# A change to a kernel

A Trainium2 kernel in raw Bass. Each change is traced through the code before it is run; then its result is given, and at the end why.

## The inputs

From the reference program:

~~~python
D_MODEL = 1024
BATCH = 1
SEQ = 256
DEPTH = 2
GRID_W = 64
CTX_LEN = 256
ATT_HEADS = 8
ATT_KV_HEADS = 2
ATT_HEAD_DIM = 64
ATT_GROUP = ATT_HEADS // ATT_KV_HEADS
WINDOW = 128
ATT_BLOCK = 128
ATT_SPAN = ATT_BLOCK + 2 * WINDOW
ROPE_THETA = 10000.0
ML_HEADS = 4
ML_QK_DIM = 64
ML_V_DIM = 128
ML_CHUNK = 64
ML_CONV = 5
GATE_CAP = 15.0
ATT_WIDTH = ATT_HEADS * ATT_HEAD_DIM
ATT_KV_WIDTH = ATT_KV_HEADS * ATT_HEAD_DIM
ML_QK_WIDTH = ML_HEADS * ML_QK_DIM
ML_WIDTH = ML_HEADS * ML_V_DIM
ML_GATES = 4 * ML_HEADS
MIX_WIDTH = ATT_WIDTH + ML_WIDTH
SPLIT_SIZES = (ATT_WIDTH, ATT_KV_WIDTH, ATT_KV_WIDTH, ML_QK_WIDTH, ML_QK_WIDTH, ML_WIDTH, ML_WIDTH, ML_GATES)
IN_WIDTH = ATT_WIDTH + 2 * ATT_KV_WIDTH + 2 * ML_QK_WIDTH + 2 * ML_WIDTH + ML_GATES
FFN_DIM = 2816
N_EXPERTS = 8
TOP_K = 2
EPS = 1e-6
HEAD_DIM = 64
N_MIX_HEADS = D_MODEL // HEAD_DIM
CONV_WIDTH = D_MODEL // 4
CONV_GROUPS = CONV_WIDTH // HEAD_DIM
RET_HEADS = (N_MIX_HEADS - CONV_GROUPS) // 2
def setup_inputs(seed=0):
    out = dict(first_inputs(seed))
    for name, value in second_inputs(seed + 1).items():
        if name != "x":
            out[name + "_2"] = value
    return out
def setup_inputs(seed=0):
    import zlib
    import numpy as np
    out = dict(_drawn_inputs(seed))
    spreads = {}
    factors = {'norm1_g': 3.488,
     'norm2_g': 3.143,
     'conv_b': 7.092,
     'attn_sink': 8.0,
     'g_att': 5.706,
     'g_ml': 7.583,
     'b_router': 8.0,
     'rel_bias_2': 5.198}
    for name, (base, spread) in spreads.items():
        noise = np.random.default_rng([zlib.crc32(name.encode()), seed]).standard_normal(out[name].shape)
        drawn = base * np.exp(spread * noise) if base else spread * noise
        out[name] = jnp.asarray(drawn.astype(out[name].dtype))
    for name, factor in factors.items():
        out[name] = (out[name] * factor).astype(out[name].dtype)
    return out
~~~

## The kernel

This version passes the check below. Parts that the changes do not touch are left out, as marked.

~~~python
import math
import numpy as np
import concourse.bass as bass
from concourse import mybir
from contextlib import ExitStack
F32 = mybir.dt.float32
BF16 = mybir.dt.bfloat16
ALU = mybir.AluOpType
ACT = mybir.ActivationFunctionType
AX = mybir.AxisListType
RING = 7
SLOT = 2048
FF = 2816
NF = FF // 128
NEG = -1.0e30
EPS = 1e-6
LN_EPS = 1e-5
ALPHA = (2.0 * 2) ** 0.25
def param_layout():
    names = []
    for l in range(2):
        names += [(f"n1g{l}", 8), (f"n2g{l}", 8), (f"bmod{l}", 48), (f"cw{l}", 20), (f"cb{l}", 4),
                  (f"bg{l}", 1), (f"sink{l}", 8), (f"gatt{l}", 4), (f"gml{l}", 4)]
        names += [(f"cw2{l}", 6), (f"l1g{l}", 8), (f"l1b{l}", 8), (f"l2g{l}", 8), (f"l2b{l}", 8),
                  (f"fcw{l}", NF * 3)]
    names += [("cond", 16), ("br", 8), ("fg", 8), ("rel", 6), ("wr", 64)]
    at, out = 0, {}
    for n, w in names:
        out[n] = (at, w)
        at += w
    return out, at
def const_layout():
    names = [("I", 128), ("M1024", 128), ("M512", 128), ("M128", 128), ("M64", 128), ("R1", 128),
             ("SW", 128), ("R2", 128), ("cos1", 256), ("sin1", 256), ("cos2", 256), ("sin2", 256),
             ("sel", 16), ("eh", 512), ("den", 16), ("mf", 128), ("mb", 128), ("dec", 1536),
             ("oh", 384), ("cm", 256), ("pref", 8), ("e8", 1024)]
    at, out = 0, {}
    for n, w in names:
        out[n] = (at, w)
        at += w
    return out, at
def constants():
    lay, n = const_layout()
    C = np.zeros((128, n), np.float32)
    def put(name, a):
        o, w = lay[name]
        C[:a.shape[0], o:o + w] = a.reshape(a.shape[0], w)
    p = np.arange(128)
    put("I", np.eye(128, dtype=np.float32))
    put("M1024", np.full((128, 128), 1 / 1024))
    put("M512", np.full((128, 128), 1 / 512))
    put("M128", np.full((128, 128), 1 / 128))
    put("M64", np.where(p[:, None] // 64 == p[None] // 64, 1 / 64, 0))
    def rot(half):
        R = np.zeros((128, 128))
        for m in range(128):
            if m % (2 * half) < half:
                R[m + half, m] = -1
            else:
                R[m - half, m] = 1
        return R
    put("R1", rot(16))
    put("R2", rot(32))
    put("SW", np.eye(128)[(p + 64) % 128])
    t = np.arange(256)
    inv1 = np.float32(10000.0) ** (-np.arange(16, dtype=np.float32) / np.float32(16))
    row = (t // 64).astype(np.float32)
    col = (t % 64).astype(np.float32)
    inv2 = np.float32(10000.0) ** (-np.arange(0, 64, 2, dtype=np.float32) / np.float32(64))
    a1 = np.zeros((128, 256), np.float32)
    a2 = np.zeros((128, 256), np.float32)
    for q in range(128):
        d = q % 64
# ... lines 74 to 78 left out
    put("sin2", np.sin(a2))
    sel = np.zeros((16, 4, 4))
    for g in range(4):
        for h in range(4):
            sel[4 * g + h, g, h] = 15.0
    put("sel", sel)
    eh = np.zeros((4, 4, 128))
    den = np.zeros((128, 4, 4))
    for h in range(4):
        eh[h, h] = 1
        den[:, h, h] = 1
    put("eh", eh)
    put("den", den)
    put("mf", np.where(p[:, None] > p[None], NEG, 0))
    put("mb", np.where(p[:, None] < p[None], NEG, 0))
    dec = np.zeros((128, 6, 256))
    diff = t[None] - p[:, None]
    for h in range(6):
        g = np.log(np.float32(1.0 - 2.0 ** (-5.0 - h)))
        dec[:, h] = np.where(diff >= 0, np.exp(np.maximum(diff, 0) * g), 0)
    put("dec", dec)
    oh = np.zeros((32, 384))
    for j in range(384):
        n = 255 - j
        if n < 0:
            continue
        if n < 16:
            b = n
        else:
            b = min(16 + int(np.float32(np.log(np.float32(n / 16))) / np.float32(math.log(8.0)) * 16), 31)
        oh[b, j] = 1
    put("oh", oh)
    k = np.arange(256)
    put("cm", np.where(k[None] - 128 > p[:, None], NEG, 0))
    put("pref", np.broadcast_to(8.0 - np.arange(8), (128, 8)))
    e8 = np.zeros((8, 8, 128))
    for e in range(8):
        e8[e, e] = 1
    put("e8", e8)
    B = np.zeros((128, 384), np.float32)
    B[:, :128] = np.eye(128)
    B[:, 128:256] = np.where(p[None] > p[:, None], NEG, 0)
    B[:, 256:384] = np.where(p[None] < p[:, None], NEG, 0)
    return C, B
class Op:
    def __init__(self, fn, after, sem=None, val=0):
        self.fn, self.sem, self.val = fn, sem, val
        self.after = []
        self.marked = False
        self.dma = sem is not None
        self.wait(*after)
    def wait(self, *after):
        for a in after:
            if isinstance(a, (list, tuple)):
                self.wait(*a)
            elif a is not None:
                a.marked = True
                self.after.append(a)
class Queue:
    def __init__(self, sem):
        self.sem, self.ops, self.pending = sem, [], []
    def do(self, fn, *after):
        op = Op(fn, after)
        op.wait(*self.pending)
        self.pending = []
        self.ops.append(op)
        return op
    def dma(self, fn, sem, val, *after):
        op = Op(fn, after, sem, val)
        op.wait(*self.pending)
        self.pending = []
        self.ops.append(op)
        return op
    def number(self):
        n = 0
        for op in self.ops:
            if op.marked and not op.dma:
                n += 1
                op.sem, op.val = self.sem, n
    def emit(self, e):
        seen = {}
        for op in self.ops:
            need = {}
            for a in op.after:
                k = id(a.sem)
                if a.val > need.get(k, (None, 0))[1]:
                    need[k] = (a.sem, a.val)
            for k, (s, v) in need.items():
                if seen.get(k, 0) < v:
                    seen[k] = v
                    e.wait_ge(s, v)
            ins = op.fn(e)
            if op.dma:
                ins.then_inc(op.sem, 16)
            elif op.marked:
                ins.then_inc(op.sem, 1)
class Slot:
    def __init__(self, n):
        self.n, self.used, self.load, self.last = n, 0, None, None
class Seg:
    def __init__(self, slot, off, w):
        self.slot, self.off, self.w = slot, off, w
class Program:
    pass
def record():
    return []
def build(nc, np_cols, nc_cols, finish_plan):
# ... lines 186 to 188 left out
    with ctx:
        def sb(name, cols, dt=F32):
            return ctx.enter_context(nc.sbuf_tensor(name, [128, cols], dt))
        def sem(name):
            return ctx.enter_context(nc.semaphore(name))
        PE, DV, AC, GP, SP = (Queue(sem(f"s_{x}")) for x in ("pe", "dve", "act", "pool", "sp"))
        s_ring = [sem(f"s_ring{i}") for i in range(RING)]
        s_par, s_out = sem("s_par"), sem("s_out")
        x_in = nc.dram_tensor("in_x", [128, 8 * 512], F32, kind="ExternalInput").ap()
        p_in = nc.dram_tensor("in_p", [128, np_cols], F32, kind="ExternalInput").ap()
        c_in = nc.dram_tensor("in_c", [128, nc_cols], F32, kind="ExternalInput").ap()
        b_in = nc.dram_tensor("in_b", [128, 384], F32, kind="ExternalInput").ap()
        out_d = nc.dram_tensor("out_y", [128, 8 * 256], F32, kind="ExternalOutput").ap()
        scratch = nc.dram_tensor("bias_scratch", [6, 128, 384], F32, kind="Internal").ap()
        ring = sb("ring", RING * SLOT)
        PR = sb("params", np_cols)
        CS = sb("consts", nc_cols)
        CB = sb("constb", 384, BF16)
        XT = sb("XT", 8 * 512)
        HT = sb("HT", 8 * 512)
        BIAS = sb("BIAS", 6 * 256)
        MOD = sb("MOD", 96)
        MS = sb("MS", 32)
        small = sb("small", 256)
        arena = sb("arena", 18800)
        banks = [ctx.enter_context(nc.psum_tensor(f"bank{i}", [128, 512], F32)) for i in range(8)]
        players, _ = param_layout()
        clay, _ = const_layout()
        def par(name, i=0, w=1, rows=128):
            o = players[name][0] + i
            return PR[0:rows, o:o + w]
        def con(name, i=0, w=None, rows=128):
            o, full = clay[name]
            w = full if w is None else w
            return CS[0:rows, o + i:o + i + w]
        def view(t, off, *dims):
            n = 1
            for d in dims:
                n *= d
            a = t[:, off:off + n]
            if len(dims) == 1:
                return a
            names = "abcd"[:len(dims)]
            return a.rearrange(f"p ({' '.join(names)}) -> p {' '.join(names)}",
                               **{names[i]: dims[i] for i in range(len(dims))})
        X = view(XT, 0, 8, 512)
        H = view(HT, 0, 8, 512)
        def seg(key, idx, r0, c0, w):
            if not stream or stream[-1].used + w > SLOT:
                s = Slot(len(stream))
                n = s.n
                dst = ring[:, (n % RING) * SLOT:(n % RING + 1) * SLOT]
                s.load = Op(lambda e, n=n, dst=dst: e.dma_start(dst, W["w"][n]), (),
                            s_ring[n % RING], 16 * (n // RING + 1))
                stream.append(s)
            s = stream[-1]
            g = Seg(s, s.used, w)
            plan.append((key, idx, r0, c0, w, s.n, s.used))
            s.used += w
            return g
        def wap(g, c=0, w=None):
            w = g.w if w is None else w
            o = (g.slot.n % RING) * SLOT + g.off + c
            return ring[:, o:o + w]
        W = {}
        free = [(b, []) for b in range(8)]
        def take():
            b, toks = free.pop(0)
            PE.pending += toks
            return b
        def give(b, *toks):
            free.append((b, list(toks)))
        def mm(out, lhsT, rhs, start, stop, *after, segs=()):
            op = PE.do(lambda e: e.matmul(out, lhsT, rhs, start=start, stop=stop,
                                          skip_group_check=True), *after)
            for g in segs:
                op.wait(g.slot.load)
                g.slot.last = op
            return op
        def tr(out, in_, *after):
            return PE.do(lambda e: e.transpose(out, in_, con("I")), *after)
        def act(out, in_, func, *after, bias=0.0, scale=1.0, accum=None):
            if accum is None:
                return AC.do(lambda e: e.activation(out, in_, func, bias=bias, scale=scale), *after)
            return AC.do(lambda e: e.activation(out, in_, func, bias=bias, scale=scale, accum_out=accum),
                         *after)
        def copy(q, out, in_, *after):
            if q is AC:
                return AC.do(lambda e: e.copy(out, in_), *after)
            return q.do(lambda e: e.tensor_copy(out, in_), *after)
        def tt(out, a, b, op, *after, q=None):
            return (q or DV).do(lambda e: e.tensor_tensor(out, a, b, op), *after)
        def ts(out, a, s1, s2, op0, op1, *after, q=None):
            if s2 is None:
                return (q or DV).do(lambda e: e.tensor_scalar(out, a, s1, None, op0), *after)
            return (q or DV).do(lambda e: e.tensor_scalar(out, a, s1, s2, op0, op1), *after)
        def stt(out, a, s, b, op0, op1, *after):
            return DV.do(lambda e: e.scalar_tensor_tensor(out=out, in0=a, scalar=s, in1=b, op0=op0,
                                                          op1=op1), *after)
        def recip(out, a, *after):
            return DV.do(lambda e: e.reciprocal(out, a), *after)
        def barrier():
            last = [q.ops[-1] for q in (PE, DV, AC, GP) if q.ops]
            for q in (PE, DV, AC, GP):
                q.pending += last
        par_n = [0]
        def load(dst, src, q=None):
            par_n[0] += 16
            return (q or AC).dma(lambda e: e.dma_start(dst, src), s_par, par_n[0])
        loads = [load(PR[:, :], p_in), load(XT[:, :], x_in), load(CS[:, :], c_in)]
        bstage = view(arena, 0, 384)
        loads.append(load(bstage, b_in))
        for q in (PE, DV, AC, GP):
            q.pending += loads
# ... lines 303 to 306 left out
        BI = view(BIAS, 0, 6, 256)
        oh = con("oh", rows=32)
# ... lines 309 to 320 left out
        cm = con("cm")
# ... lines 322 to 340 left out
        def mod_gain(l, name, chunk, *after):
            md = view(MOD, 0, 48, 2)
            ms = view(MS, 0 if name == "n1g" else 16, 8, 2)
            g = par(f"{name}{l}", 0, 8)
            return stt(ms, md[:, 8 * chunk:8 * chunk + 8, :], 1.0,
                       g.unsqueeze(2).to_broadcast([128, 8, 2]), ALU.add, ALU.mult, *after)
        SQ = view(arena, 17264, 2, 512)
        RS = view(arena, 18288, 512)
        sq_free = [None, None]
        def stats(src, nblk, n, mat, eps, *after):
            b = take()
            for k in range(nblk):
                s = act(SQ[:, k % 2, 0:n], src(k), ACT.Square, sq_free[k % 2], *after)
                m = mm(banks[b][:, 0:n], mat, SQ[:, k % 2, 0:n], k == 0, k == nblk - 1, s)
                sq_free[k % 2] = m
            r = RS[:, 0:n]
            o = ts(r, banks[b][:, 0:n], eps, None, ALU.add, None, m)
            give(b, o)
            o = recip(r, r, o)
            return act(r, r, ACT.Sqrt, o)
        def adaln(name, shift, t0, *after):
# ... lines 362 to 375 left out
            return out
        def gemm(key, idx, c0, rhs, n, nk=8, M=128, after=None):
            b = take()
            for k in range(nk):
                g = seg(key, idx, 128 * k, c0, M)
                op = mm(banks[b][0:M, 0:n], wap(g), rhs(k), k == 0, k == nk - 1,
                        after[k] if after else None, segs=[g])
            return b, op
        def gemm_tok(key, idx, c0, w, lhs, toks, after=None):
            gs = [seg(key, idx, 128 * k, c0, w) for k in range(8)]
            for tb in toks:
                b = take()
                for k in range(8):
                    op = mm(banks[b][:, 0:w], lhs(k, tb), wap(gs[k]), k == 0, k == 7,
                            after[k] if after else None, segs=[gs[k]])
                yield tb, b, op
# ... lines 392 to 412 left out
        for l in range(2):
# ... lines 414 to 420 left out
            Q = view(arena, 0, 4, 512)
            KZ = view(arena, 2048, 4, 512)
            V_A = view(arena, 4096, 4, 128)
            OM = view(arena, 4608, 4, 512)
            QM = view(arena, 6656, 2, 512)
            KMZ = view(arena, 7680, 4, 512)
            V_M = view(arena, 9728, 4, 512)
            CP = view(arena, 11776, 4, 520)
            GR = view(arena, 13856, 512)
            TMP = view(arena, 14368, 2, 512)
# ... lines 431 to 434 left out
            tmp_free = [None, None]
            def rope(dst, src_ready, q_ap, i, R, cos, sin, w=256):
                b = take()
                m = mm(banks[b][:, 0:w], con(R), q_ap, True, True, src_ready)
                a = tt(TMP[:, i % 2, 0:w], banks[b][:, 0:w], con(sin), ALU.mult, m, tmp_free[i % 2])
                give(b, a)
                c = tt(dst, q_ap, con(cos), ALU.mult, a)
                d = tt(dst, dst, TMP[:, i % 2, 0:w], ALU.add, c)
                tmp_free[i % 2] = d
                return d
# ... lines 445 to 451 left out
            KA = TMP
            b, op = gemm("w_in", (l,), 512, lambda k: H[:, k, :], 512, after=ht)
            KF = view(arena, 15392, 512)
            KSW = view(arena, 15904, 512)
# ... lines 456 to 533 left out
            AT = H
            PB = view(arena, 11776, 2, 512)
            PT = view(arena, 14368, 2, 4, 256)
# ... lines 537 to 541 left out
            def scores(i):
                h, c, qb = tiles[i]
                nk = 512 if c else 256
                b = take()
                q0 = 256 * c + 128 * qb
                j = 2 * (h // 4) + h % 2
                op = mm(banks[b][:, 0:nk], Q[:, h // 2, q0:q0 + 128], KZ[:, j, 0:nk], True, not c)
                if c:
                    lo = 384 if qb == 0 else 256
                    op = mm(banks[b][:, lo:lo + 128], IB, WM0 if qb == 0 else WM1, False, True)
                score_of[i] = (b, op)
            obank = {}
            scores(0)
            for i, (h, c, qb) in enumerate(tiles):
# ... lines 556 to 559 left out
                P = PB[:, i % 2, 0:128 * nkb]
# ... lines 561 to 585 left out
            ROW = view(arena, 0, 2, 512)
            LF = view(arena, 1024, 2, 512)
            BC = view(arena, 2048, 2, 512)
            MX = view(arena, 3072, 2, 512)
            MLN = view(arena, 11776, 2, 4, 512)[:, :, :, :]
            WD = view(arena, 15872, 2, 512)
            SWD = [view(arena, 0, 2048)]
# ... lines 593 to 607 left out
            def scan(out, a, c, init, o0, o1, *after):
                return DV.do(lambda e: e.tensor_tensor_scan(out, a, c, init, o0, o1), *after)
# ... lines 610 to 629 left out
            UC = small[:, 128:160]
            uc = copy(DV, UC, banks[b][:, 0:32], m)
            give(b, uc)
            MR = view(arena, 4096, 2, 512)
# ... lines 634 to 650 left out
            NUM = MLN
            NB = [view(arena, 4096, 512), view(arena, 5120 - 512 + 0, 512)]
            WT = view(arena, 15872, 2, 512)
            ST = view(arena, 4608 - 4608, 1)
            SWT = view(arena, 5120 - 5120, 1)
            wt_free = [None, None]
            SWR = view(HT, 2048, 4, 512)
# ... lines 658 to 746 left out
            def residual(b, op, m, chunk, lo):
                toks = []
                for c, (u_, v_) in ((0, (256, 512)), (1, (0, 256))):
                    if u_ < lo:
                        continue
                    toks.append(stt(X[:, m, u_:v_], banks[b][:, u_ - lo:v_ - lo],
                                    md[:, 8 * chunk + m, c:c + 1], X[:, m, u_:v_], ALU.mult, ALU.add, op))
                give(b, toks)
                return toks
# ... lines 756 to 759 left out
            barrier()
            ht = adaln("n2g", 3, t0)
            if l == 0:
                G = view(arena, 0, NF, 512)
                AS = view(arena, 11264, 2, 512)
                as_free = [None, None]
                gt = []
                for m in range(NF):
                    ba, oa = gemm("ffn_w1", (0,), 128 * m, lambda k: H[:, k, :], 512, after=ht)
                    bb, ob_ = gemm("ffn_w3", (0,), 128 * m, lambda k: H[:, k, :], 512)
                    s = act(AS[:, m % 2, :], banks[ba][:, :], ACT.Silu, oa, as_free[m % 2])
                    give(ba, s)
                    o = tt(G[:, m, :], AS[:, m % 2, :], banks[bb][:, :], ALU.mult, s, ob_)
                    give(bb, o)
                    as_free[m % 2] = o
                    gt.append(o)
                for m in range(8):
                    b, op = gemm("ffn_w2", (0,), 128 * m, lambda k: G[:, k, :], 512, nk=NF, after=gt)
                    residual(b, op, m, 5, 0)
            else:
                LG = view(small, 0, 2, 8)
                b = take()
                wr = view(PR, players["wr"][0], 8, 8)
                for tb in range(2):
                    for k in range(8):
                        m = mm(banks[b][:, 8 * tb:8 * tb + 8], H[:, k, 256 + 128 * tb:384 + 128 * tb],
                               wr[:, k, :], k == 0, k == 7, ht[k])
                bro = par("br", 0, 8).unsqueeze(1).to_broadcast([128, 2, 8])
                o = tt(LG, banks[b][:, 0:16].rearrange("p (t e) -> p t e", e=8), bro, ALU.add, m)
                give(b, o)
                rt = view(small, 16, 13, 2, 8)
                pref = con("pref").unsqueeze(1).to_broadcast([128, 2, 8])
                def top(src, oneh, val, tmp, *after):
                    o = DV.do(lambda e: e.tensor_reduce(val[:, :, 0:1], src, AX.X, ALU.max), *after)
                    o = tt(tmp, src, val[:, :, 0:1].to_broadcast([128, 2, 8]), ALU.is_equal, o)
                    o = tt(tmp, tmp, pref, ALU.mult, o)
                    o2 = DV.do(lambda e: e.tensor_reduce(val[:, :, 1:2], tmp, AX.X, ALU.max), o)
                    return tt(oneh, tmp, val[:, :, 1:2].to_broadcast([128, 2, 8]), ALU.is_equal, o2)
                oh1, oh2, v1, v2, tm, l2 = (rt[:, i] for i in range(6))
                o1 = top(LG, oh1, v1, tm, o)
                o = stt(l2, oh1, -3.0e38, LG, ALU.mult, ALU.add, o1)
                o2 = top(l2, oh2, v2, tm, o)
                wv = rt[:, 6]
                o = tt(wv[:, :, 0:1], v2[:, :, 0:1], v1[:, :, 0:1], ALU.subtract, o2)
                o = act(wv[:, :, 1:2], wv[:, :, 0:1], ACT.Exp, o)
                o = ts(wv[:, :, 2:3], wv[:, :, 1:2], 1.0, None, ALU.add, None, o)
                o = recip(wv[:, :, 3:4], wv[:, :, 2:3], o)
                o = tt(wv[:, :, 4:5], wv[:, :, 1:2], wv[:, :, 3:4], ALU.mult, o)
                o = tt(oh1, oh1, wv[:, :, 3:4].to_broadcast([128, 2, 8]), ALU.mult, o)
                o = tt(oh2, oh2, wv[:, :, 4:5].to_broadcast([128, 2, 8]), ALU.mult, o)
                cw = rt[:, 7]
                o = tt(cw, oh1, oh2, ALU.add, o)
                CR = view(arena, 13000, 256)
                CE = view(arena, 13312, 8, 256)
                zr = GP.do(lambda e: e.memset(CR, 0.0))
                b = take()
                for tb in range(2):
                    m = mm(banks[b][0:8, 128 * tb:128 * tb + 128], cw[:, tb, :], con("I"), True, True, o)
                cr = copy(DV, CR[0:8, :], banks[b][0:8, 0:256], m, zr)
                give(b, cr)
                for e_ in range(8):
                    b = take()
                    m = mm(banks[b][:, 0:256], con("e8", 128 * e_, 128), CR, True, True, cr)
                    ce = copy(AC, CE[:, e_, :], banks[b][:, 0:256], m)
                    give(b, ce)
                G = view(arena, 0, 2, NF, 256)
                AS = view(arena, 11264, 2, 512)
                as_free = [None, None]
                g_free = [None, None]
                yb = [take() for _ in range(4)]
                n = 0
                for e_ in range(8):
                    gt = []
                    for m in range(NF):
                        ba = take()
                        for key, c0 in (("exp_w1", 0), ("exp_w3", 256)):
                            for k in range(8):
                                g = seg(key, (0, e_), 128 * k, 128 * m, 128)
                                op = mm(banks[ba][:, c0:c0 + 256], wap(g), H[:, k, 256:512],
                                        k == 0, k == 7, ht[k], segs=[g])
                        a_ = AS[:, n % 2, 0:256]
                        s = act(a_, banks[ba][:, 0:256], ACT.Silu, op, as_free[n % 2])
                        t_ = AS[:, n % 2, 256:512]
                        o = tt(t_, a_, banks[ba][:, 256:512], ALU.mult, s)
                        give(ba, o)
                        gg = G[:, e_ % 2, m, :]
                        o = tt(gg, t_, CE[:, e_, :], ALU.mult, o, ce, g_free[e_ % 2])
                        as_free[n % 2] = o
                        gt.append(o)
                        n += 1
                    for m in range(8):
                        dst = banks[yb[m // 2]][:, 256 * (m % 2):256 * (m % 2) + 256]
                        for k in range(NF):
                            g = seg("exp_w2", (0, e_), 128 * k, 128 * m, 128)
                            op = mm(dst, wap(g), G[:, e_ % 2, k, :],
                                    e_ == 0 and k == 0 and m % 2 == 0, e_ == 7 and k == NF - 1,
                                    gt[k], segs=[g])
                    g_free[e_ % 2] = op
                for m in range(8):
                    o = stt(X[:, m, xs], banks[yb[m // 2]][:, 256 * (m % 2):256 * (m % 2) + 256],
                            md[:, 40 + m, 0:1], X[:, m, xs], ALU.mult, ALU.add, op)
                    if m % 2:
                        give(yb[m // 2], o)
            barrier()
        xs = slice(256, 512)
        r = stats(lambda k: X[:, k, xs], 8, 256, con("M1024"), EPS)
        for k in range(8):
            stt(X[:, k, xs], X[:, k, xs], par("fg", k), RS[:, 0:256], ALU.mult, ALU.mult, r)
        barrier()
        def layer_norm(gname, bname):
            b = take()
            for k in range(8):
                m = mm(banks[b][:, 0:256], con("M1024"), X[:, k, xs], k == 0, k == 7)
            mu = SQ[:, 1, 256:512]
            c = copy(DV, mu, banks[b][:, 0:256], m)
            give(b, c)
            sub = [tt(X[:, k, xs], X[:, k, xs], mu, ALU.subtract, c) for k in range(8)]
            b = take()
            for k in range(8):
                s = act(H[:, k, 0:256], X[:, k, xs], ACT.Square, sub[k])
                m = mm(banks[b][:, 0:256], con("M1024"), H[:, k, 0:256], k == 0, k == 7, s)
            r = RS[:, 0:256]
            o = ts(r, banks[b][:, 0:256], LN_EPS, None, ALU.add, None, m)
            give(b, o)
            o = recip(r, r, o)
            o = act(r, r, ACT.Sqrt, o)
            for k in range(8):
                o2 = stt(X[:, k, xs], X[:, k, xs], par(gname, k), r, ALU.mult, ALU.mult, o)
                act(X[:, k, xs], X[:, k, xs], ACT.Identity, o2, bias=par(bname, k))
            barrier()
        for l in range(2):
            RQ = view(arena, 0, 3, 256)
            RK = view(arena, 768, 6, 256)
            RV = view(arena, 2304, 2, 384)
            RG = view(arena, 3072, 3, 256)
            MQ = view(arena, 3840, 3, 256)
            MK = view(arena, 4608, 6, 256)
            MV = view(arena, 6144, 2, 384)
            CBb = view(arena, 6912, 2, 256)
            CC = view(arena, 7424, 2, 256)
            ZC = view(arena, 7936, 2, 260)
            TMP = view(arena, 8456, 2, 256)
            RO = view(arena, 8968, 3, 256)
            PB = view(arena, 9736, 2, 256)
            PT = view(arena, 10248, 2, 2, 256)
            SWR = view(arena, 11272, 4, 256)
            MM_ = view(arena, 12296, 2, 256)
            TK = view(arena, 12808, 3, 256)
            z1 = GP.do(lambda e: e.memset(arena[:, 768:2304], 0.0))
            z2 = GP.do(lambda e: e.memset(arena[:, 4608:6144], 0.0))
            z3 = GP.do(lambda e: e.memset(arena[:, 7936:8456], 0.0))
# ... lines 911 to 913 left out
            tmp_free = [None, None]
            def rotary(dst, q_ap, ready, i):
                b = take()
                m = mm(banks[b][:, 0:256], con("R2"), q_ap, True, True, ready)
                a = tt(TMP[:, i % 2, :], banks[b][:, 0:256], con("sin2"), ALU.mult, m, tmp_free[i % 2])
                give(b, a)
                c = tt(q_ap, q_ap, con("cos2"), ALU.mult, a)
                toks = []
                for d_, r0, r1 in dst:
                    toks.append(tt(d_, q_ap[r0:r1, :], TMP[r0:r1, i % 2, :], ALU.add, c))
                tmp_free[i % 2] = toks
                return toks
# ... lines 926 to 983 left out
            CAT = view(HT, 0, 8, 256)
# ... lines 985 to 1020 left out
            SS = view(arena, 13600, 2, 256)
# ... lines 1022 to 1025 left out
            def scores2(i):
                h, qb = tiles[i]
                nk = 128 * (qb + 1)
                b = take()
                op = mm(banks[b][:, 0:nk], MQ[:, h // 2, 128 * qb:128 * qb + 128], MK[:, h, 0:nk], True, True)
                sc[i] = (b, op)
            scores2(0)
            for i, (h, qb) in enumerate(tiles):
# ... lines 1034 to 1037 left out
                S_ = SS[:, i % 2, 0:nk]
# ... lines 1039 to 1070 left out
            G = view(arena, 0, NF, 256)
            AP_ = view(arena, 5632, 2, 258)
            AC_ = view(arena, 6148, 2, 256)
            zp = GP.do(lambda e: e.memset(arena[:, 5632:6148], 0.0))
            ap_free = [None, None]
            ac_free = [None, None]
            gt = []
            for m_ in range(NF):
                b = take()
                for c0, f0 in ((0, 0), (256, FF)):
                    for k in range(8):
                        g = seg("w_up_2", (l,), 128 * k, f0 + 128 * m_, 128)
                        op = mm(banks[b][:, c0:c0 + 256], wap(g), X[:, k, xs], k == 0, k == 7, segs=[g])
                i = m_ % 2
                c = copy(AC, AP_[:, i, 2:258], banks[b][:, 0:256], op, zp, ap_free[i])
                y = AC_[:, i, :]
                o = ts(y, AP_[:, i, 0:256], par(f"fcw{l}", 3 * m_), None, ALU.mult, None, c, ac_free[i])
                for j in range(1, 3):
                    o = stt(y, AP_[:, i, j:j + 256], par(f"fcw{l}", 3 * m_ + j), y, ALU.mult, ALU.add, o)
                ap_free[i] = o
                s = act(y, y, ACT.Gelu, o)
                o = tt(G[:, m_, :], y, banks[b][:, 256:512], ALU.mult, s)
                give(b, o)
                ac_free[i] = o
                gt.append(o)
            for m_ in range(8):
                b, op = gemm("w_down_2", (l,), 128 * m_, lambda k: G[:, k, :], 256, nk=NF, after=gt)
                o = stt(X[:, m_, xs], X[:, m_, xs], ALPHA, banks[b][:, 0:256], ALU.mult, ALU.add, op)
                give(b, o)
            barrier()
            layer_norm(f"l2g{l}", f"l2b{l}")
        out_v = out_d.rearrange("p (k t) -> p k t", k=8)
        AC.dma(lambda e: e.dma_start(out_v, X[:, :, xs]), s_out, 16)
        stored = AC.ops[-1]
        nslots = len(stream)
        W["w"] = nc.dram_tensor("in_w", [nslots, 128, SLOT], F32, kind="ExternalInput").ap()
        for s in stream:
            if s.n >= RING:
                s.load.wait(stream[s.n - RING].last)
            SP.ops.append(s.load)
        for q in (PE, DV, AC, GP, SP):
            q.number()
        block = ctx.enter_context(nc.Block())
        @block.sync
        def _(e):
            SP.emit(e)
        @block.tensor
        def _(e):
            PE.emit(e)
        @block.vector
        def _(e):
            DV.emit(e)
        @block.scalar
        def _(e):
            AC.emit(e)
            e.wait_ge(s_out, 16)
        @block.gpsimd
        def _(e):
            GP.emit(e)
    return plan, nslots
def pack_params(I):
    lay, n = param_layout()
    P = np.zeros((128, n), np.float32)
    def put(name, a):
        o, w = lay[name]
        P[:a.shape[0], o:o + w] = a.reshape(a.shape[0], w)
    def cols(v):
        return np.asarray(v).reshape(-1, 128).T
    def cols_k(v):
        v = np.asarray(v)
        return v.reshape(v.shape[0], -1, 128).transpose(2, 1, 0).reshape(128, -1)
    for l in range(2):
        put(f"n1g{l}", cols(I["norm1_g"][l]))
        put(f"n2g{l}", cols(I["norm2_g"][l]))
        put(f"bmod{l}", cols(I["b_mod"][l]))
        put(f"cw{l}", cols_k(I["conv_w"][l]))
        put(f"cb{l}", cols(I["conv_b"][l]))
        put(f"bg{l}", I["b_gates"][l].reshape(16, 1))
        put(f"sink{l}", np.broadcast_to(I["attn_sink"][l], (128, 8)))
        put(f"gatt{l}", cols(I["g_att"][l]))
        put(f"gml{l}", cols(I["g_ml"][l]))
# ... lines 1152 to 1157 left out
    put("cond", np.stack([cols(I["c"][0]), cols(I["c_ctx"])], axis=2))
    put("br", np.broadcast_to(I["b_router"][0], (128, 8)))
    put("fg", cols(I["final_g"]))
    put("rel", I["rel_bias_2"])
    put("wr", I["w_router"][0].reshape(8, 128, 8).transpose(1, 0, 2))
    return P
def kernel(**inputs):
    import concourse.bacc as _bacc
    from concourse.bass_utils import run_bass_kernel_spmd as _run
    I = {k: np.ascontiguousarray(v) for k, v in inputs.items()}
# ... lines 1168 to 1170 left out
    for key, idx, r0, c0, w, n, off in plan:
# ... lines 1172 to 1175 left out
    C, B = constants()
# ... lines 1177 to 1181 left out
~~~

## The check

Each version is built for the chip and then run in the instruction-level simulator with its race detector on. The run must end, and the outputs must be finite and agree with the reference within bounds. A version can fail by a data race, a semaphore race, a deadlock, NaN or inf, wrong values, a read of memory that it has not written, or a refusal by the build. The simulator fills memory that was never written with NaN and refuses most reads of bytes that still belong to an earlier tile.

## Change 1, to the kernel above

~~~diff
--- before.py
+++ after.py
@@ -33,7 +33,7 @@
     names = [("I", 128), ("M1024", 128), ("M512", 128), ("M128", 128), ("M64", 128), ("R1", 128),
              ("SW", 128), ("R2", 128), ("cos1", 256), ("sin1", 256), ("cos2", 256), ("sin2", 256),
              ("sel", 16), ("eh", 512), ("den", 16), ("mf", 128), ("mb", 128), ("dec", 1536),
-             ("oh", 384), ("cm", 256), ("pref", 8), ("e8", 1024)]
+             ("oh", 384), ("cm", 256), ("pref", 8), ("tri", 128), ("one", 128), ("iota", 256)]
     at, out = 0, {}
     for n, w in names:
         out[n] = (at, w)
@@ -111,10 +111,9 @@
     k = np.arange(256)
     put("cm", np.where(k[None] - 128 > p[:, None], NEG, 0))
     put("pref", np.broadcast_to(8.0 - np.arange(8), (128, 8)))
-    e8 = np.zeros((8, 8, 128))
-    for e in range(8):
-        e8[e, e] = 1
-    put("e8", e8)
+    put("tri", np.where(p[:, None] <= p[None], 1, 0))
+    put("one", np.ones((128, 128)))
+    put("iota", np.broadcast_to(np.arange(256), (128, 256)))
     B = np.zeros((128, 384), np.float32)
     B[:, :128] = np.eye(128)
     B[:, 128:256] = np.where(p[None] > p[:, None], NEG, 0)
@@ -125,6 +124,7 @@
         self.fn, self.sem, self.val = fn, sem, val
         self.after = []
         self.marked = False
+        self.case = None
         self.dma = sem is not None
         self.wait(*after)
     def wait(self, *after):
@@ -137,8 +137,9 @@
 class Queue:
     def __init__(self, sem):
         self.sem, self.ops, self.pending = sem, [], []
-    def do(self, fn, *after):
+    def do(self, fn, *after, case=None):
         op = Op(fn, after)
+        op.case = case
         op.wait(*self.pending)
         self.pending = []
         self.ops.append(op)
@@ -155,9 +156,26 @@
             if op.marked and not op.dma:
                 n += 1
                 op.sem, op.val = self.sem, n
-    def emit(self, e):
+    def emit(self, e, wide_test=None):
         seen = {}
-        for op in self.ops:
+        at = 0
+        while at < len(self.ops):
+            case = self.ops[at].case
+            end = at
+            while end < len(self.ops) and self.ops[end].case == case:
+                end += 1
+            run = self.ops[at:end]
+            at = end
+            if case is None:
+                self.emit_run(e, run, seen)
+                continue
+            other = dict(seen)
+            with e.If(wide_test(e, case)):
+                self.emit_run(e, run, other, True)
+            with e.Else():
+                self.emit_run(e, run, seen, False)
+    def emit_run(self, e, run, seen, *form):
+        for op in run:
             need = {}
             for a in op.after:
                 k = id(a.sem)
@@ -167,7 +185,7 @@
                 if seen.get(k, 0) < v:
                     seen[k] = v
                     e.wait_ge(s, v)
-            ins = op.fn(e)
+            ins = op.fn(e, *form)
             if op.dma:
                 ins.then_inc(op.sem, 16)
             elif op.marked:
@@ -210,6 +228,7 @@
         MOD = sb("MOD", 96)
         MS = sb("MS", 32)
         small = sb("small", 256)
+        CNT = sb("CNT", 8, mybir.dt.int32)
         arena = sb("arena", 18800)
         banks = [ctx.enter_context(nc.psum_tensor(f"bank{i}", [128, 512], F32)) for i in range(8)]
         players, _ = param_layout()
@@ -251,6 +270,7 @@
             o = (g.slot.n % RING) * SLOT + g.off + c
             return ring[:, o:o + w]
         W = {}
+        counts = {}
         free = [(b, []) for b in range(8)]
         def take():
             b, toks = free.pop(0)
@@ -799,8 +819,10 @@
                 o1 = top(LG, oh1, v1, tm, o)
                 o = stt(l2, oh1, -3.0e38, LG, ALU.mult, ALU.add, o1)
                 o2 = top(l2, oh2, v2, tm, o)
+                sel = rt[:, 8]
+                osel = tt(sel, oh1, oh2, ALU.add, o2)
                 wv = rt[:, 6]
-                o = tt(wv[:, :, 0:1], v2[:, :, 0:1], v1[:, :, 0:1], ALU.subtract, o2)
+                o = tt(wv[:, :, 0:1], v2[:, :, 0:1], v1[:, :, 0:1], ALU.subtract, osel)
                 o = act(wv[:, :, 1:2], wv[:, :, 0:1], ACT.Exp, o)
                 o = ts(wv[:, :, 2:3], wv[:, :, 1:2], 1.0, None, ALU.add, None, o)
                 o = recip(wv[:, :, 3:4], wv[:, :, 2:3], o)
@@ -808,26 +830,102 @@
                 o = tt(oh1, oh1, wv[:, :, 3:4].to_broadcast([128, 2, 8]), ALU.mult, o)
                 o = tt(oh2, oh2, wv[:, :, 4:5].to_broadcast([128, 2, 8]), ALU.mult, o)
                 cw = rt[:, 7]
-                o = tt(cw, oh1, oh2, ALU.add, o)
-                CR = view(arena, 13000, 256)
-                CE = view(arena, 13312, 8, 256)
-                zr = GP.do(lambda e: e.memset(CR, 0.0))
+                ocw = tt(cw, oh1, oh2, ALU.add, o)
+                tri, ones = con("tri"), con("one")
                 b = take()
+                mm(banks[b][:, 0:8], tri, sel[:, 0, :], True, True, osel)
+                mm(banks[b][:, 8:16], ones, sel[:, 0, :], True, False)
+                mm(banks[b][:, 8:16], tri, sel[:, 1, :], False, True)
+                mm(banks[b][0:1, 16:24], ones[:, 0:1], sel[:, 0, :], True, False)
+                m = mm(banks[b][0:1, 16:24], ones[:, 0:1], sel[:, 1, :], False, True)
+                pos = rt[:, 9]
+                o = tt(pos, banks[b][:, 0:16].rearrange("p (t e) -> p t e", e=8), sel, ALU.mult, m, osel)
+                opos = ts(pos, pos, -1.0, None, ALU.add, None, o)
+                ocnt = copy(DV, CNT[0:1, :], banks[b][0:1, 16:24], m)
+                give(b, o, ocnt)
+                cnt_ready = ocnt
+                HTOK = view(arena, 0, 2, 1024)
+                HG = view(arena, 2048, 8, 256)
+                G = view(arena, 4096, NF, 256)
+                YS = view(arena, 9728, 2, 1024)
+                YA = view(arena, 11776, 8, 256)
+                AS = view(arena, 13824, 2, 256)
+                PK = view(arena, 14336, 2, 256)
+                PW = view(arena, 14848, 2, 256)
+                SC = view(arena, 15360, 2, 256)
+                htok = []
                 for tb in range(2):
-                    m = mm(banks[b][0:8, 128 * tb:128 * tb + 128], cw[:, tb, :], con("I"), True, True, o)
-                cr = copy(DV, CR[0:8, :], banks[b][0:8, 0:256], m, zr)
-                give(b, cr)
-                for e_ in range(8):
+                    for hf in range(2):
+                        b = take()
+                        for k in range(4):
+                            m = tr(banks[b][:, 128 * k:128 * k + 128],
+                                   H[:, 4 * hf + k, 256 + 128 * tb:384 + 128 * tb], ht[4 * hf + k])
+                        c = copy(AC if hf else DV, HTOK[:, tb, 512 * hf:512 * hf + 512], banks[b][:, :], m)
+                        give(b, c)
+                        htok.append(c)
+                free_of = {"pk": None, "pw": None, "sc": None, "hg": None, "g": None, "ys": None}
+                as_free = [None, None]
+                def pick(e_):
+                    for tb in range(2):
+                        o = ts(PK[:, tb, :], con("iota"), pos[:, tb, e_:e_ + 1], None, ALU.is_equal, None,
+                               opos, free_of["pk"])
+                    bs = [take() for _ in range(4)]
+                    outs = []
+                    for d in range(8):
+                        def go(e, wide, d=d):
+                            n = 256 if wide else 128
+                            dst = banks[bs[d // 2]][:, 256 * (d % 2):256 * (d % 2) + n]
+                            for tb in range(2):
+                                i = e.matmul(dst, HTOK[:, tb, 128 * d:128 * d + 128], PK[:, tb, 0:n],
+                                             start=tb == 0, stop=tb == 1, skip_group_check=True)
+                            return i
+                        m = PE.do(go, o, htok, case=e_)
+                        if d % 2:
+                            c = copy(AC if d % 4 == 1 else DV, HG[:, d - 1:d + 1, :],
+                                     banks[bs[d // 2]][:, :].rearrange("p (d n) -> p d n", d=2), m, free_of["hg"])
+                            give(bs[d // 2], c)
+                            outs += [c, c]
+                    free_of["pk"] = m
+                    return outs
+                def spread_ready(e_):
+                    for tb in range(2):
+                        o = ts(PW[:, tb, :], con("iota"), pos[:, tb, e_:e_ + 1], cw[:, tb, e_:e_ + 1],
+                               ALU.is_equal, ALU.mult, opos, ocw, free_of["pw"])
                     b = take()
-                    m = mm(banks[b][:, 0:256], con("e8", 128 * e_, 128), CR, True, True, cr)
-                    ce = copy(AC, CE[:, e_, :], banks[b][:, 0:256], m)
-                    give(b, ce)
-                G = view(arena, 0, 2, NF, 256)
-                AS = view(arena, 11264, 2, 512)
-                as_free = [None, None]
-                g_free = [None, None]
-                yb = [take() for _ in range(4)]
+                    for sbk in range(2):
+                        for tb in range(2):
+                            dst = banks[b][:, 256 * sbk + 128 * tb:256 * sbk + 128 * tb + 128]
+                            src = PW[:, tb, 128 * sbk:128 * sbk + 128]
+                            m = PE.do(lambda e, wide, dst=dst, src=src: e.transpose(dst, src, con("I")), o,
+                                      case=e_)
+                    free_of["pw"] = m
+                    c = copy(AC, SC, banks[b][:, :].rearrange("p (s t) -> p s t", s=2), m, free_of["sc"])
+                    give(b, c)
+                    return c
+                def spread(e_, ys, sc):
+                    for q in range(4):
+                        b = take()
+                        def go(e, wide, q=q, b=b):
+                            for d in (2 * q, 2 * q + 1):
+                                dst = banks[b][:, 256 * (d % 2):256 * (d % 2) + 256]
+                                for sbk in range(2 if wide else 1):
+                                    i = e.matmul(dst, YS[:, sbk, 128 * d:128 * d + 128], SC[:, sbk, :],
+                                                 start=sbk == 0, stop=sbk == (1 if wide else 0),
+                                                 skip_group_check=True)
+                            return i
+                        m = PE.do(go, ys, sc, case=e_)
+                        ya = YA[:, 2 * q:2 * q + 2, :]
+                        src = banks[b][:, :].rearrange("p (d n) -> p d n", d=2)
+                        if e_ == 0:
+                            o = copy(DV, ya, src, m)
+                        else:
+                            o = tt(ya, ya, src, ALU.add, m)
+                        give(b, o)
+                    free_of["ys"] = free_of["sc"] = m
+                    return o
                 n = 0
+                late = None
+                hg = pick(0)
                 for e_ in range(8):
                     gt = []
                     for m in range(NF):
@@ -835,31 +933,49 @@
                         for key, c0 in (("exp_w1", 0), ("exp_w3", 256)):
                             for k in range(8):
                                 g = seg(key, (0, e_), 128 * k, 128 * m, 128)
-                                op = mm(banks[ba][:, c0:c0 + 256], wap(g), H[:, k, 256:512],
-                                        k == 0, k == 7, ht[k], segs=[g])
-                        a_ = AS[:, n % 2, 0:256]
-                        s = act(a_, banks[ba][:, 0:256], ACT.Silu, op, as_free[n % 2])
-                        t_ = AS[:, n % 2, 256:512]
-                        o = tt(t_, a_, banks[ba][:, 256:512], ALU.mult, s)
+                                def go(e, wide, ba=ba, c0=c0, g=g, k=k):
+                                    w = 256 if wide else 128
+                                    return e.matmul(banks[ba][:, c0:c0 + w], wap(g), HG[:, k, 0:w],
+                                                    start=k == 0, stop=k == 7, skip_group_check=True)
+                                op = PE.do(go, hg[k], g.slot.load, case=e_)
+                                g.slot.last = op
+                        s = act(AS[:, n % 2, :], banks[ba][:, 0:256], ACT.Silu, op, as_free[n % 2])
+                        o = tt(G[:, m, :], AS[:, n % 2, :], banks[ba][:, 256:512], ALU.mult, s, op,
+                               free_of["g"])
                         give(ba, o)
-                        gg = G[:, e_ % 2, m, :]
-                        o = tt(gg, t_, CE[:, e_, :], ALU.mult, o, ce, g_free[e_ % 2])
                         as_free[n % 2] = o
                         gt.append(o)
                         n += 1
-                    for m in range(8):
-                        dst = banks[yb[m // 2]][:, 256 * (m % 2):256 * (m % 2) + 256]
-                        for k in range(NF):
-                            g = seg("exp_w2", (0, e_), 128 * k, 128 * m, 128)
-                            op = mm(dst, wap(g), G[:, e_ % 2, k, :],
-                                    e_ == 0 and k == 0 and m % 2 == 0, e_ == 7 and k == NF - 1,
-                                    gt[k], segs=[g])
-                    g_free[e_ % 2] = op
+                        if m == 3 and late is not None:
+                            last_add = late()
+                            late = None
+                    free_of["hg"] = op
+                    sc = spread_ready(e_)
+                    if e_ < 7:
+                        hg = pick(e_ + 1)
+                    yb = [take() for _ in range(4)]
+                    for k in range(NF):
+                        g = seg("exp_w2", (0, e_), 128 * k, 0, 1024)
+                        def go(e, wide, g=g, k=k, yb=yb):
+                            for sbk in ((1, 0) if wide else (0,)):
+                                for hf in range(2):
+                                    i = e.matmul(banks[yb[2 * sbk + hf]][:, :],
+                                                 G[:, k, 128 * sbk:128 * sbk + 128], wap(g, 512 * hf, 512),
+                                                 start=k == 0, stop=k == NF - 1, skip_group_check=True)
+                            return i
+                        op = PE.do(go, gt[k], g.slot.load, case=e_)
+                        g.slot.last = op
+                    free_of["g"] = op
+                    ys = []
+                    for i in range(4):
+                        c = copy(AC if i % 2 else DV, YS[:, i // 2, 512 * (i % 2):512 * (i % 2) + 512],
+                                 banks[yb[i]][:, :], op, free_of["ys"])
+                        give(yb[i], c)
+                        ys.append(c)
+                    late = lambda e_=e_, ys=ys, sc=sc: spread(e_, ys, sc)
+                last_add = late()
                 for m in range(8):
-                    o = stt(X[:, m, xs], banks[yb[m // 2]][:, 256 * (m % 2):256 * (m % 2) + 256],
-                            md[:, 40 + m, 0:1], X[:, m, xs], ALU.mult, ALU.add, op)
-                    if m % 2:
-                        give(yb[m // 2], o)
+                    stt(X[:, m, xs], YA[:, m, :], md[:, 40 + m, 0:1], X[:, m, xs], ALU.mult, ALU.add, last_add)
             barrier()
         xs = slice(256, 512)
         r = stats(lambda k: X[:, k, xs], 8, 256, con("M1024"), EPS)
@@ -1116,7 +1232,11 @@
             SP.emit(e)
         @block.tensor
         def _(e):
-            PE.emit(e)
+            def more_than_half(e, case):
+                if case not in counts:
+                    counts[case] = e.value_load(CNT[0:1, case:case + 1], min_val=0, max_val=256)
+                return counts[case] > 128
+            PE.emit(e, more_than_half)
         @block.vector
         def _(e):
             DV.emit(e)
~~~

### Trace

1. Hunks in order.
 - `const_layout` and `constants`: `e8` (1024 columns) goes out; `tri`, `one`, `iota` (512 columns) come in.
 - `Op.case`, `Queue.do(case=)`: a tag on ops.
 - `emit`: groups consecutive ops of equal `case`; a tagged run is emitted twice, in `e.If(wide_test(e, case))` and in `e.Else()`.
 - `emit_run`: the old waits, instruction and increment, with an extra argument.
 - `CNT`: new int32 SBUF tensor, 8 columns. `counts`: a dict of loaded values.
 - Router: `sel`, `pos`, count matmuls into one bank, `CNT` written, `HTOK`, then `pick`, `spread_ready`, `spread`.
 - Expert loop: matmuls over gathered `HG`, with 128 or 256 columns by count; `exp_w2` segments become 1024 wide.
 - Tensor block: `more_than_half` calls `e.value_load(CNT[0:1, case:case + 1], ...)` on PE.

2. Constants and space. `tri[p,m] = 1` for p <= m, so `tri` as lhsT gives an inclusive prefix count. The constants shrink by 512 columns and `CNT` adds 32 bytes, so space cannot be what fails. No `con("e8"` remains in the printed lines; the setup lines left out cannot be checked.

3. Small buffers. `rt = view(small, 16, 13, 2, 8)` ends at 16 + 208 = 224 <= 256, and indices 8 and 9 are inside. In the arena: HTOK 0-2048, HG 2048-4096, G 4096-9728, YS 9728-11776, YA 11776-13824, AS to 14336, PK to 14848, PW to 15360, SC to 15872. These neither overlap one another nor reach SQ at 17264.

4. Count bank. Columns 0:8 are one finished group. Columns 8:16 open with start=True, which clears the bits of the whole bank but not its data, then `tri` adds `sel[:,1]`. Columns 16:24 on row 0 do the same with two matmuls. No group is still open when another starts, so accumulation is right. `pos` is prefix * sel - 1: unselected tokens get -1 and never match `iota`. Block 1 starts from block 0's totals. The numbers are right.

5. Do both branches keep semaphores consistent? `number()` gives each marked op one value; each branch emits every op of the run with its waits, and one increment for each marked op. `other` and `seen` start equal and the two walks see the same ops, so `seen` after Else holds for either path. Where `go` issues several matmuls, the waits precede the first and the increment sits on the last; the Trainium skill's TensorE page says matmuls start and complete in program order. That closes.

6. Who orders the read of `CNT`? The writer is DVE: `ocnt = copy(DV, CNT[0:1, :], banks[b][0:1, 16:24], m)`. Then `cnt_ready = ocnt`, and that name is used nowhere afterwards. The reader is PE: `counts[case] = e.value_load(CNT[0:1, case:case + 1], ...)`. It is not an `Op`, so it carries no `after` list.

7. An indirect wait could still cover it. Trace the banks. After the LG bank is given back, call the free list g0, f1..f6, LG. The count matmuls take g0, and `give(b, o, ocnt)` puts it at the end: f1..f6, LG, g0. HTOK takes f1, f2, f3, f4 and returns each: f5, f6, LG, g0, f1.... Then `pick(0)` takes `bs` = f5, f6, LG, g0, so `PE.pending` gains `ocnt`. The first case-0 op therefore does wait on `ocnt`.

8. But where is that wait emitted? In `emit`, `with e.If(wide_test(e, case)):` evaluates `wide_test` first, which emits the `value_load`; only inside the body does `self.emit_run(e, run, other, True)` emit `e.wait_ge(s, v)`. So on PE's stream the load of `CNT[0,0]` comes before the wait on `ocnt`.

9. Do the PE ops before the first case run order it? They are the count matmuls (waiting on `osel`), then sixteen `tr` ops waiting on `ht[...]` and the tokens of f1..f4. The `osel` wait precedes `m` and hence `ocnt`. The f1..f4 tokens come from uses before the LG bank's give, earlier than `ocnt`. `ht` is adaln's output, also older than `ocnt`. No wait on a DVE value at or above `ocnt`'s exists on PE before the load. `ocnt` itself waits on `m`, a PE matmul, so DVE writes `CNT` after PE's own matmul completes, while PE's stream runs on through the transposes to the load. Nothing orders write and read.

10. Consequence. The load of case 0 is unordered against the DVE write of `CNT[0:1, :]`: a data race on SBUF. If it lands early, it also reads bytes nobody wrote (`CNT` has no initial write), which could give a meaningless count. That second effect depends on timing: sixteen transposes stand in PE's stream before the load, against three small DVE ops plus semaphore latency. Cases 1 to 7 are first loaded after case 0's run, whose waits include `ocnt`, so only case 0 is exposed.

11. Remaining places. `pick(e_+1)` rewrites HG only after `free_of["hg"]`, the last w1/w3 matmul; PK, PW, SC and YS carry matching tokens. G of the next expert waits on `free_of["g"]`. In the narrow form the copies read whole banks, including columns not freshly written; those feed only columns that the narrow matmuls skip, and earlier uses have normally filled the banks. In `spread` the narrow form takes only `sbk` 0 of YS, so stale YS is unused.

12. Bank supply and weights. `pick` holds 4 banks and gives all back before `yb` takes 4; `spread` takes them one at a time. Weight slots are consumed in the order `seg` makes them, so the ring cannot cycle. Packing of the 1024-wide segment is in `kernel`, partly left out; the plan tuple carries `w`. DVE reads of `pos[:, tb, e_:e_ + 1]` and `cw` as [P,1] scalars are fp32 and legal.

13. Forecast. The fault in steps 6 to 10 is on every schedule: no wait between the DVE write and the PE read for case 0, which the race detector should report. An uninitialised read is the same place on an early schedule and ranks second; a refusal of `If`, `Else` or `value_load` by the builder cannot be derived from the printed lines and ranks lower. A data race is expected first.

Verdict before the run: it fails with a data race (chance of passing: 8 in 100).

### Result

The version read memory that it had not written, or went out of bounds.

~~~text
RuntimeError: Attempt to read data for sbuf tensor CNT (id: 16) accessed memory that's uninitialized
~~~

## Why change 1 failed

Another version passed the same check. Against the failing version:

~~~diff
--- before.py
+++ after.py
@@ -843,7 +843,10 @@
                 opos = ts(pos, pos, -1.0, None, ALU.add, None, o)
                 ocnt = copy(DV, CNT[0:1, :], banks[b][0:1, 16:24], m)
                 give(b, o, ocnt)
-                cnt_ready = ocnt
+                def load_counts(e):
+                    for i in range(8):
+                        counts[i] = e.value_load(CNT[0:1, i:i + 1], min_val=0, max_val=256)
+                PE.do(load_counts, ocnt)
                 HTOK = view(arena, 0, 2, 1024)
                 HG = view(arena, 2048, 8, 256)
                 G = view(arena, 4096, NF, 256)
@@ -956,7 +959,7 @@
                     yb = [take() for _ in range(4)]
                     for k in range(NF):
                         g = seg("exp_w2", (0, e_), 128 * k, 0, 1024)
-                        def go(e, wide, g=g, k=k, yb=yb):
+                        def go(e, wide, g=g, k=k, yb=yb, G=G):
                             for sbk in ((1, 0) if wide else (0,)):
                                 for hf in range(2):
                                     i = e.matmul(banks[yb[2 * sbk + hf]][:, :],
@@ -1233,8 +1236,6 @@
         @block.tensor
         def _(e):
             def more_than_half(e, case):
-                if case not in counts:
-                    counts[case] = e.value_load(CNT[0:1, case:case + 1], min_val=0, max_val=256)
                 return counts[case] > 128
             PE.emit(e, more_than_half)
         @block.vector
~~~

The message reports a read of `CNT` before any write. `with e.If(wide_test(e, case)):` calls `more_than_half` first, so `counts[case] = e.value_load(CNT[0:1, case:case + 1], min_val=0, max_val=256)` is emitted ahead of the waits that `emit_run` places inside the branch. The wait on `ocnt`, through bank reuse in `pick(0)`, therefore comes too late. `cnt_ready = ocnt` is never used.

The last relevant wait before the load is on `osel`. After `osel`, DVE still has seven ops of the weight chain, with an ACT `Exp` between them, then `pos`, `opos` and `ocnt`. PE meanwhile has only five count matmuls and sixteen transposes to issue, so the load likely arrives first. No other printed line writes `CNT`.

The repair's `PE.do(load_counts, ocnt)` makes the load an op whose wait is emitted before it, and deletes the load from `more_than_half`. That cures the missing order.

The deciding rule comes from the code's emission order and the message. The missing order would matter on a chip too: the Trainium skill's architecture page says engines synchronize only through semaphores, so a stale count could choose the wrong branch.

The trace in hindsight. Steps 6 to 9 found the place, but step 10 made the uninitialized read a mere timing matter, weighing sixteen transposes against "three small DVE ops". It did not count the chain ahead of `pos` on DVE: seven ops and the wait for `Exp`, all queued after `osel` and before `ocnt`. Step 13 then put the race first, though a first-ever write missed by its reader shows as unwritten memory.

Step 11 closed `G` too soon. The `exp_w2` `go` runs at emission and takes `G` from `build`, after `G = view(arena, 0, NF, 256)` rebinds it. It would read columns 0 to 5632, over HTOK, HG and the first six blocks of the gate products, while the gate products sit at `view(arena, 4096, NF, 256)`: wrong operands, and likely unordered reads of HG (not run). The passing version binds `G=G`. The old code built its slices before queuing, through `mm`'s arguments, which protected it.

To carry over. When a recorded-op kernel gains a branch, check that the load feeding its condition is emitted after the wait on its writer, and count the writer engine's queue ahead of that write. Check also that a deferred closure binds names which are reassigned before emission.
